# A change to a kernel

A Trainium2 kernel in Tile for eight cores. Each change is traced through the code before it is run; then its result is given, and at the end why.

## The inputs

From the reference program:

~~~python
D_MODEL = 1024
BATCH = 1
SEQ = 512
DEPTH = 2
CTX_LEN = 256
GRID_W = 64
HEAD_DIM = 64
EPS = 1e-6
GDN_HEADS = 4
GDN_DK = 64
GDN_DV = 64
GDN_CONV = 3
GDN_CHUNK = 64
ATT_HEADS = 8
ATT_KV_HEADS = 2
ATT_GROUPS = ATT_HEADS // ATT_KV_HEADS
Q_BLOCK = 128
ROPE_THETA = 10000.0
SC_CH = 256
SC_CONV = 3
MIX_WIDTH = GDN_HEADS * GDN_DV + ATT_HEADS * HEAD_DIM + SC_CH
D_FF = 2816
N_EXPERTS = 8
TOP_K = 2
D_FF_EXPERT = 1408
N_DENSE = (DEPTH + 1) // 2
N_MOE = DEPTH // 2
A_QKV = GDN_HEADS * (2 * GDN_DK + GDN_DV)
A_Z = GDN_HEADS * GDN_DV
_SIZES = (A_QKV, A_Z, 2 * GDN_HEADS, 2 * GDN_HEADS,
          ATT_HEADS * HEAD_DIM, ATT_KV_HEADS * HEAD_DIM, ATT_KV_HEADS * HEAD_DIM,
          SC_CH, SC_CH, SC_CH)
IN_COLS = sum(_SIZES)
SPLIT_IDX = tuple(sum(_SIZES[:i + 1]) for i in range(len(_SIZES) - 1))
kernel_name = "hybrid_parallel_gdn_gqa_shortconv_moe_dit"
F32 = jnp.float32
~~~

The reference program's inputs, by name, type and shape, before any split over the cores:

~~~text
x: bfloat16 [1, 512, 1024]
c: bfloat16 [1, 1024]
ctx: bfloat16 [1, 256, 1024]
c_ctx: bfloat16 [1024]
w_mod: bfloat16 [2, 1024, 6144]
b_mod: bfloat16 [2, 6144]
norm1: bfloat16 [2, 1024]
norm2: bfloat16 [2, 1024]
w_in: bfloat16 [2, 1024, 2576]
conv_a: bfloat16 [2, 3, 768]
a_log: bfloat16 [2, 2, 4]
dt_bias: bfloat16 [2, 2, 4]
gdn_norm: bfloat16 [2, 64]
q_norm: bfloat16 [2, 64]
k_norm: bfloat16 [2, 64]
conv_c: bfloat16 [2, 3, 256]
w_out: bfloat16 [2, 1024, 1024]
ffn_w_gate: bfloat16 [1, 1024, 2816]
ffn_w_up: bfloat16 [1, 1024, 2816]
ffn_w_down: bfloat16 [1, 2816, 1024]
router: bfloat16 [1, 1024, 8]
moe_w_gate: bfloat16 [1, 8, 1024, 1408]
moe_w_up: bfloat16 [1, 8, 1024, 1408]
moe_w_down: bfloat16 [1, 8, 1408, 1024]
norm_f: bfloat16 [1024]
~~~

## The kernel

This version passes the check below. Parts that the changes do not touch are left out, as marked.

~~~python
import ml_dtypes
import numpy as np
import concourse.bass as bass
from concourse import mybir
bf = mybir.dt.bfloat16
f32 = mybir.dt.float32
hf = mybir.dt.float16
i32 = mybir.dt.int32
YS = 1.0 / 64
AF = mybir.ActivationFunctionType
OP = mybir.AluOpType
AX = mybir.AxisListType
G8 = [list(range(8))]
D = 1024
KT = 8
EPS = 1e-6
NB16 = 17
NB32 = 3
NA16 = 5
NA32 = 1
def input_shard_spec():
    mesh = ("core_a", "core_b", "hbm")
    return {
        "w_mod": (None, None, mesh),
        "b_mod": (None, mesh),
        "ffn_w_gate": (None, None, mesh),
        "ffn_w_up": (None, None, mesh),
        "moe_w_gate": (None, mesh, None, None),
        "moe_w_up": (None, mesh, None, None),
        "moe_w_down": (None, mesh, None, None),
    }
def _tables():
    i = np.arange(128)
    I, J = i[:, None], i[None, :]
# ... lines 35 to 80 left out
def kernel(tc, ins, outs):
    nc = tc.nc
    from contextlib import ExitStack
    with ExitStack() as st:
        st.enter_context(tc.manual_schedule(engines={mybir.EngineType.SP}))
        _body(tc, nc, ins, outs, st)
def _body(tc, nc, ins, outs, st):
    from contextlib import ExitStack
    V, S, P, T = nc.vector, nc.scalar, nc.gpsimd, nc.tensor
# ... lines 90 to 96 left out
    mo_d = nc.inline_tensor(mo_np, name="tbl_mo")
    con = st.enter_context(tc.sbuf_pool(name="con", bufs=1))
    wp = st.enter_context(tc.sbuf_pool(name="wp", bufs=1))
    act = st.enter_context(tc.sbuf_pool(name="act", bufs=1))
# ... lines 101 to 105 left out
    def pg_(name):
        return psg.tile([128, 512], f32, name=name, tag="g")
    def pa_(name):
        return psa.tile([128, 512], f32, name=name, tag="a")
    def small(name="small", tag="small"):
        return pss.tile([128, 512], f32, name=name, tag=tag)
    def keep_clock(region, n):
        N = region.shape[-1]
        for _ in range(n):
            last = T.matmul(region, lhsT=CB[:, 0:128], rhs=CB[:, 0:1].to_broadcast([128, N]), start=True, stop=True)
        return last
    pid_s = nc.sync.partition_id()
    pid_g = P.partition_id()
    CB = con.tile([128, 9 * 128], hf, name="CB")
    vrow = con.tile([52, 128], bf, name="vrow")
    crow = con.tile([16, 128], bf, name="crow")
    xt = sta.tile([128, 6, D], bf, name="xt")
    wmod = [None, None]
    def load_x(t):
        nc.sync.dma_start(out=xt[:, t:t + 2, :], in_=ins["x"][0, t * 128:t * 128 + 256].rearrange("(t p) d -> p t d", p=128))
    def load_wmod(l):
        wmod[l] = wp.tile([128, KT, 768], bf, name="wmod", tag="wo") if l == 0 else act.tile([128, KT, 768], bf, name="wmod1", tag="hall")
        for h in range(4):
            if l == 0 and h in (0, 2):
                load_x({0: 0, 2: 2}[h])
            nc.sync.dma_start(out=wmod[l][:, 2 * h:2 * h + 2, :], in_=ins["w_mod"][l].rearrange("(k p) c -> p k c", p=128)[:, 2 * h:2 * h + 2, :])
    S.dma_start(out=CB[:, 0:128], in_=cb_d[:, 0:128])
    P.dma_start(out=vrow[40:52, :], in_=ins["b_mod"].rearrange("l (c p) -> (l c) p", p=128))
    P.dma_start(out=vrow[0:16, :], in_=ins["norm1"].rearrange("l (k p) -> (l k) p", p=128))
    P.dma_start(out=vrow[16:32, :], in_=ins["norm2"].rearrange("l (k p) -> (l k) p", p=128))
    P.dma_start(out=vrow[32:40, :], in_=ins["norm_f"].rearrange("(k p) -> k p", p=128))
    nc.sync.dma_start(out=crow[0:8, :], in_=ins["c"][0].rearrange("(k p) -> k p", p=128))
    nc.sync.dma_start(out=crow[8:16, :], in_=ins["c_ctx"].rearrange("(k p) -> k p", p=128))
    load_wmod(0)
    nc.sync.dma_start(out=xt[:, 4:6, :], in_=ins["ctx"][0].rearrange("(t p) d -> p t d", p=128))
    ident = CB[:, 0:128]
    bones = CB[:, 128:256]
    m16, m32, m64, m128 = (CB[:, (2 + j) * 128:(3 + j) * 128] for j in range(4))
    rotT = CB[:, 768:896]
    selk = CB[0:64, 896:1024]
    selq = CB[0:64, 1024:1152]
    wi_t = [None, None]
    wz_t = [None, None]
    wi_cols = [None]
    def load_win(l, wi=None, sel=slice(0, 11)):
        if wi is None:
            wi = wp.tile([128, KT, 482], bf, name="wi", tag="wi")
        w = ins["w_in"][l]
        src = lambda off, n: w[:, bass.ds(off, n)].rearrange("(k p) c -> p k c", p=128)
        if wi_cols[0] is None:
            head = pid_s % 4
            kv = pid_s // 4
            wi_cols[0] = (
                (416, 1680 + kv * 64, 64),
                (384, 2320 + pid_s * 32, 32),
                (480, 1024 + pid_s, 1),
                (481, 1032 + pid_s, 1),
                (0, 256 + head * 64, 64),
                (64, 512 + head * 64, 64),
                (256, head * 64, 64),
                (320, 1808 + pid_s * 32, 32),
                (352, 2064 + pid_s * 32, 32),
                (128, 1040 + pid_s * 64, 64),
                (192, 1552 + kv * 64, 64),
            )
        for dst, off, n in wi_cols[0][sel]:
            nc.sync.dma_start(out=wi[:, :, dst:dst + n], in_=src(off, n))
        wi_t[l] = wi
        return wi
    def load_wz(l):
        wz = wp.tile([128, KT, 256], bf, name="wz", tag="wz")
        nc.sync.dma_start(out=wz[:], in_=ins["w_in"][l][:, 768:1024].rearrange("(k p) c -> p k c", p=128))
        wz_t[l] = wz
    vec2 = con.tile([32, 128], bf, name="vec2")
    V.memset(vec2[:], 0.0)
    def load_vec2():
        head_g = pid_g % 4
        h64 = head_g * 64
        c32 = pid_g * 32
        for l in range(2):
            P.dma_start(out=vec2[3 * l:3 * l + 3, :].rearrange("j (a b) -> j a b", a=2),
                        in_=ins["conv_a"][l][:, 256:768].rearrange("j (a b) -> j a b", a=2)[:, :, bass.ds(h64, 64)])
            P.dma_start(out=vec2[6 + 3 * l:9 + 3 * l, 0:64], in_=ins["conv_a"][l][:, bass.ds(h64, 64)])
            P.dma_start(out=vec2[16 + 3 * l:19 + 3 * l, 0:32], in_=ins["conv_c"][l][:, bass.ds(c32, 32)])
        P.dma_start(out=vec2[12:14, 0:64], in_=ins["q_norm"][:, :])
        P.dma_start(out=vec2[12:14, 64:128], in_=ins["k_norm"][:, :])
        P.dma_start(out=vec2[14:16, 0:64], in_=ins["gdn_norm"][:, :])
        P.dma_start(out=vec2[14:16, 64:128], in_=ins["gdn_norm"][:, :])
    sc4 = con.tile([128, 4], bf, name="sc4")
    inclT_t = con.tile([128, 128], f32, name="inclT")
    inclT = inclT_t[:]
    MK = con.tile([128, 2, 128], bf, name="MK")
    SG = con.tile([76, 24], bf, name="SG")
    CS = con.tile([128, 2, 768], hf, name="CS")
    cosT, sinT = CS[:, 0, :], CS[:, 1, :]
    oh = con.tile([128, 8], f32, name="oh")
    rt = con.tile([128, KT, 8], bf, name="rt")
    xo = sta.tile([96, D], bf, name="xo")
    def loads_behind_mod(gate):
        y = nc.sync
        wi = load_win(0, None, slice(0, 0))
        g = P.tensor_copy(wi[0:1, 0, 480:481], gate)
        with tc.issue_after(g.ins):
            load_vec2()
        load_win(0, wi, slice(0, 2))
        y.dma_start(out=xo[0:64, :], in_=ins["x"][0, bass.ds(pid_s * 64, 64), :])
        y.dma_start(out=xo[64:96, :], in_=ins["ctx"][0, bass.ds(pid_s * 32, 32), :])
        load_win(0, wi, slice(2, 11))
        y.dma_start(out=CB[:, 128:], in_=cb_d[:, 128:])
        y.dma_start(out=inclT, in_=dm_d[bass.ds((pid_s // 4) * 128, 128), :])
        y.dma_start(out=MK[:], in_=mk_d[bass.ds((pid_s // 4) * 128, 128), :].rearrange("p (a b) -> p a b", a=2))
        y.dma_start(out=SG[:], in_=sg_d[:, :])
        for i, nm in enumerate(("a_log", "dt_bias")):
            y.dma_start(out=sc4[:, 2 * i:2 * i + 2], in_=ins[nm].rearrange("l a b -> (a b) l")[bass.ds(pid_s, 1), :].to_broadcast([128, 2]))
        load_wz(0)
        y.dma_start(out=CS[:], in_=cs_d[:, :].rearrange("p (a b) -> p a b", a=2))
        y.dma_start(out=oh[:], in_=oh_d[bass.ds(pid_s, 1), :].to_broadcast([128, 8]))
        y.dma_start(out=rt[:], in_=ins["router"][0].rearrange("(k p) e -> p k e", p=128))
    wo_t = [None, None]
    def load_wo(l, wo=None):
        if wo is None:
            wo = wp.tile([128, KT, D], bf, name="wo", tag="wo")
        w = ins["w_out"][l]
        nc.sync.dma_start(out=wo[:, 0:2, :], in_=w[0:256].rearrange("(k p) c -> p k c", p=128))
        for k0, nb, r0 in ((2, 4, 256), (6, 2, 768)):
            src = w[r0:r0 + 128 * nb].rearrange("(r b a) c -> r a b c", b=nb, a=16)
            for r in range(8):
                nc.sync.dma_start(out=wo[16 * r:16 * r + 16, k0:k0 + nb, :], in_=src[r])
        wo_t[l] = wo
    identb = con.tile([128, 128], bf, name="identb")
    V.tensor_copy(identb[:], ident)
    epst = con.tile([128, 1], f32, name="epst")
    V.memset(epst[:], EPS)
    onesb = con.tile([128, 128], bf, name="onesb")
    V.memset(onesb[:], 1.0)
    zero = con.tile([128, 1], bf, name="zero")
    V.memset(zero[:], 0.0)
    onesf = con.tile([128, 128], f32, name="onesf")
    P.memset(onesf[:], 1.0)
    identf = con.tile([128, 128], f32, name="identf")
    V.tensor_copy(identf[:], ident)
    tc.keep_in_program_order(S.preload_act_table_set("natural_log_exp_and_others"))
    def tp_small(src, n, name):
        ps = psa.tile([128, 1024], bf, name="tp_" + name, tag="a")
        T.transpose(ps[:, 0:n], src, identb[0:n, 0:n])
        o = con.tile([128, n], f32, name=name)
        V.tensor_copy(o[:], ps[:, 0:n])
        return o
    ct = tp_small(crow[:], 16, "ct")
    sg = con.tile([128, 16], f32, name="sg")
# ... lines 256 to 258 left out
    sT = con.tile([128, KT, 2], hf, name="sT")
# ... lines 260 to 265 left out
    def do_mod(l):
        nonlocal vt
        pt = pg_("modpt")
        for k in range(KT):
            for c in range(6):
                mod_last = T.matmul(pt[:, 2 * c:2 * c + 2], lhsT=wmod[l][:, k, c * 128:(c + 1) * 128], rhs=sT[:, k, :], start=(k == 0 and c == 0), stop=(k == KT - 1 and c == 5))
        if vt is None:
            with tc.issue_after(mod_last.ins):
                vt = tp_small(vrow[:], 52, "vt")
        mine = con.tile([128, 12], f32, name=f"mmine{l}")
        V.tensor_tensor(out=mine[:].rearrange("p (c a) -> p c a", a=2), in0=pt[:, 0:12].rearrange("p (c a) -> p c a", a=2),
                        in1=vt[:, 40 + 6 * l:46 + 6 * l].unsqueeze(2).to_broadcast([128, 6, 2]), op=OP.add)
        return mine
    def share_mod(l, mine):
        full = con.tile([128, 8, 12], f32, name=f"mfull{l}")
        allgather(full[:], mine[:], "R p f -> S p R f")
        mod[l] = full[:].rearrange("p r (c a) -> p (r c) a", a=2)
    def allgather(dst, src, pat):
        with tc.collective(replica_groups=G8, shared_outs=[dst], sems=1) as cc:
            (r,) = cc.sems
            inc = cc.remote_dma_broadcast_einops(dst, src, remote_sem=r, repeat=pat)
            cc.wait_inc(r, inc, acquire=[dst])
    def alltoall(pairs):
        with tc.collective(replica_groups=G8, shared_outs=[d for d, _, _ in pairs], sems=len(pairs)) as cc:
            for sem, (d, s, pat) in zip(cc.sems, pairs):
                inc = cc.remote_dma_broadcast_einops(d, s, remote_sem=sem, rearrange=pat, sizes={"a": 16} if " a)" in pat else None)
                cc.wait_inc(sem, inc, acquire=[d])
    def gain(l, norm, j, name):
        g = con.tile([128, KT, 2], f32, name=name)
        gain.last = V.scalar_tensor_tensor(out=g[:], in0=mod[l][:, j * 8:j * 8 + 8, :], scalar=1.0,
                               in1=norm.unsqueeze(2).to_broadcast([128, KT, 2]), op0=OP.add, op1=OP.mult)
        return g
    mine0 = do_mod(0)
# ... lines 299 to 301 left out
    xT = act.tile([128, KT, 96], f32, name="xT")
    loads_behind_mod(mine0[0:1, 0:1])
    ss = con.tile([128, 6], f32, name="ss")
    rs0 = con.tile([128, 6], f32, name="rs0")
    xn = sta.tile([128, 6, D], hf, name="xn")
    for t in range(6):
        junk = sta.tile([128, D], bf, name="junk", tag=f"junk{t % 2}")
        if t in (3, 5):
            V.scalar_tensor_tensor(out=junk[:], in0=xt[:, t, :], scalar=1.0, in1=xt[:, t, :], op0=OP.mult, op1=OP.mult, accum_out=ss[:, t:t + 1])
        else:
            S.activation(junk[:], xt[:, t, :], AF.Square, accum_out=ss[:, t:t + 1])
        if t % 2:
            with tc.high_priority():
                S.activation(rs0[:, t - 1:t + 1], ss[:, t - 1:t + 1], AF.Ln, scale=1.0 / D, bias=epst[:])
                S.activation(rs0[:, t - 1:t + 1], rs0[:, t - 1:t + 1], AF.Exp, scale=-0.5)
            with ExitStack() as es:
                if t > 1:
                    es.enter_context(tc.issue_after(G0_ins.ins))
                for u in (t - 1, t):
                    V.tensor_scalar_mul(xn[:, u, :], xt[:, u, :], rs0[:, u:u + 1])
    keep_clock(small("warm")[:], 11)
    def norm_mod(l, norm, jsc, jsh, h, nl, ncx, tagname):
        n = nl + ncx
        g = gain(l, norm, jsc, f"g{tagname}")
        sq = act.tile([128, KT, 96], bf, name="nsq", tag="nsq")
        for kk in (slice(0, 4), slice(4, 8)):
            S.activation(sq[:, kk, 0:n], xT[:, kk, 0:n], AF.Square)
        t1 = act.tile([128, KT, 96], f32, name="nt1", tag="nt1")
        parts = [(half, p) for half in range(2) for p in ((V, 4 * half, 4 * half + 3), (P, 4 * half + 3, 4 * half + 4))]
        for half, (eng, k0, k1) in parts:
            for a, lo, m in ((0, 0, nl), (1, nl, ncx)):
                if m:
                    eng.tensor_tensor(out=t1[:, k0:k1, lo:lo + m], in0=xT[:, k0:k1, lo:lo + m], in1=g[:, k0:k1, a:a + 1].to_broadcast([128, k1 - k0, m]), op=OP.mult)
        ps = small("nps")
        for k in range(KT):
            T.matmul(ps[:, 0:n], lhsT=onesb[:], rhs=sq[:, k, 0:n], start=(k == 0), stop=(k == KT - 1))
        rs = act.tile([128, 96], f32, name="nrs", tag="nrs")
        S.activation(rs[:, 0:n], ps[:, 0:n], AF.Ln, scale=1.0 / D, bias=epst[:])
        S.activation(rs[:, 0:n], rs[:, 0:n], AF.Exp, scale=-0.5)
        for half, (eng, k0, k1) in parts:
            K = slice(k0, k1)
            eng.tensor_tensor(out=t1[:, K, 0:n], in0=t1[:, K, 0:n], in1=rs[:, 0:n].unsqueeze(1).to_broadcast([128, k1 - k0, n]), op=OP.mult)
            for a, lo, m in ((0, 0, nl), (1, nl, ncx)):
                if m:
                    norm_mod.last = eng.tensor_tensor(out=h[:, K, lo:lo + m], in0=t1[:, K, lo:lo + m],
                                      in1=mod[l][:, jsh * 8 + k0:jsh * 8 + k1, a:a + 1].to_broadcast([128, k1 - k0, m]), op=OP.add)
    def gather_h(dst, src):
        pieces = [(dst[:, :, 2 * i:2 * i + 2, :], src[:, 2 * i:2 * i + 2, :]) for i in range(4)]
        with tc.collective(replica_groups=G8, shared_outs=[d for d, _ in pieces], sems=4) as cc:
            incs = [cc.remote_dma_broadcast_einops(d, x, remote_sem=cc.sems[i], repeat="R p k f -> S p R k f") for i, (d, x) in enumerate(pieces)]
            for i, (d, _) in enumerate(pieces):
                cc.wait_inc(cc.sems[i], incs[i], acquire=[d])
    def residual(l, j, ps3, nl, ncx, sc=64.0):
        gs = act.tile([128, KT, 2], f32, name="gs", tag="gs", bufs=2)
        V.tensor_scalar_mul(gs[:], mod[l][:, j * 8:j * 8 + 8, :], sc)
        for hh in range(2):
            for a, lo, m in ((0, 0, nl), (1, nl, ncx)):
                if not m:
                    continue
                ks = slice(4 * hh, 4 * hh + 4)
                t = act.tile([128, 4, 64], f32, name="rtmp", tag="rtmp", bufs=2)
                V.tensor_tensor(out=t[:, :, 0:m], in0=ps3[hh][:, :, lo:lo + m],
                                in1=gs[:, 4 * hh:4 * hh + 4, a:a + 1].to_broadcast([128, 4, m]), op=OP.mult)
                V.tensor_tensor(out=xT[:, ks, lo:lo + m], in0=xT[:, ks, lo:lo + m], in1=t[:, :, 0:m], op=OP.add)
    dirv = V.partition_id() // 4
    dirg = pid_g // 4
    dira = S.partition_id() // 4
    FWD = (4, 5, 0, 1, 2, 3)
    BWD = (5, 4, 3, 2, 1, 0)
    def slot(s, d):
        df = BWD[s] - FWD[s]
        return FWD[s] + d * df if df >= 0 else FWD[s] - d * (-df)
    v2t = None
    def mixer(l, hr, hown, hl):
        with tc.sbuf_pool(name=f"mix{l}", bufs=1, reuse_waits="tile") as mp:
            _mixer(l, hr, hown, hl, mp)
    def _mixer(l, hr, hown, hl, mp):
# ... lines 379 to 381 left out
        HALF = ((0, 512), (512, 256))
        def t16(name, np_=128, n=768):
            return mp.tile([np_, n], hf, name=name, tag="t16", bufs=NB16)
        def a16(name, np_=128):
            return mp.tile([np_, 768], hf, name=name, tag="a16", bufs=NA16)
        def proj(M0, M1, n_tok, name, alloc):
            out = []
            for lo, n in HALF:
                if lo >= n_tok:
                    continue
                ps = alloc(name)
                for k in range(KT):
                    T.matmul(ps[0:M1 - M0, 0:n], lhsT=wi[:, k, M0:M1], rhs=hr(k, lo, n), start=(k == 0), stop=(k == KT - 1))
                out.append((ps, lo, n))
            return out
        def proj_part(out, M0, M1, ks):
            for ps, lo, n in out:
                for k in ks:
                    T.matmul(ps[0:M1 - M0, 0:n], lhsT=wi[:, k, M0:M1], rhs=hr(k, lo, n), start=(k == 0), stop=(k == KT - 1))
        def padded(name, np_):
            t = t16(name, np_, 772)
            P.memset(t[:, 0:1], 0.0)
            P.memset(t[:, 513:514], 0.0)
            P.memset(t[:, 770:772], 0.0)
            return t
        def diag3(np_, col, name):
            dg = mp.tile([128, 3, 128], hf, name="dg" + name, tag="dg" + name)
            for j in range(3):
                P.tensor_scalar(out=dg[0:np_, j, 0:np_], in0=CB[0:np_, 0:np_], scalar1=v2t[0:np_, col + j:col + j + 1], scalar2=0.0, op0=OP.mult, op1=OP.add)
            return dg
        def conv(xc, dg, np_, name, n_tok, alloc):
            out = []
            for lo, n in HALF:
                if lo >= n_tok:
                    continue
                off = 0 if lo == 0 else 513
                ps = alloc("cv" + name)
                for j in range(3):
                    T.matmul(ps[0:np_, 0:n], lhsT=dg[0:np_, j, 0:np_], rhs=xc[0:np_, off + j:off + j + n], start=(j == 0), stop=(j == 2))
                out.append((ps, lo, n))
            return out
        def unpad(t, np_, lo, n):
            o = 1 + lo if lo < 512 else 2 + lo
            return t[0:np_, o:o + n]
        if last:
            keep_clock(small("warm")[:], 22)
            outA = [(pg_("psA"), lo, n) for lo, n in HALF]
            outC = [(pg_("psC"), lo, n) for lo, n in HALF if lo < nq]
            for kq in range(2):
                proj_part(outA, 0, 128, range(2 * kq, 2 * kq + 2))
        ab = mp.tile([128, 2, 6], f32, name="ab", tag="ab")
        vch = mp.tile([128, 6, 96], hf, name="vch", tag="vch")
        for tt in range(2):
# ... lines 435 to 437 left out
            for t in range(3):
                for p0, pn, lh in hl(3 * tt + t):
                    for k in range(KT):
                        vab_last = T.matmul(vab3[p0:p0 + pn, t, :], lhsT=lh(k), rhs=wi[:, k, 384:482], start=(k == 0), stop=(k == KT - 1))
            V.tensor_scalar(out=ab[:, 0, ts], in0=vab3[:, :, 96], scalar1=sc4[:, 2 + l:3 + l], scalar2=None, op0=OP.add)
            V.tensor_scalar(out=ab[:, 1, ts], in0=vab3[:, :, 97], scalar1=-1.0, scalar2=None, op0=OP.mult)
            V.tensor_copy(vch[:, ts, :], vab3[:, :, 0:96])
        vtok = vch[:, :, 32:96]
        if not last:
            nonlocal v2t
            with tc.issue_after(vab_last.ins):
                v2t = tp_small(vec2[:], 32, "v2t")
                V.tensor_scalar_mul(v2t[:, 14:16], v2t[:, 14:16], YS)
        with (tc.issue_after(norm_mod.last.ins) if last else ExitStack()):
            dgA, dgQ, dgU = diag3(128, 3 * l, "A"), diag3(64, 6 + 3 * l, "Q"), diag3(32, 16 + 3 * l, "U")
        ea = mp.tile([128, 1], f32, name="ea", tag="ea")
        S.activation(ea[:], sc4[:, l:l + 1], AF.Exp)
        e1 = mp.tile([128, 2, 6], f32, name="e1", tag="e1")
        S.activation(e1[:], ab[:], AF.Abs)
# ... lines 457 to 459 left out
        g6 = lambda name: mp.tile([128, 6], f32, name=name, tag=name)
        be = g6("be")
        S.activation(be[:], e1[:, 1, :], AF.Exp, scale=-1.0)
        la = mp.tile([128, 6], f32, name="la", tag="la")
        V.tensor_scalar(out=la[:], in0=e1[:, 0, :], scalar1=ea[:], scalar2=-1.0, op0=OP.mult, op1=OP.mult)
        gps = small("gps")
        T.matmul(gps[:, 0:6], lhsT=inclT, rhs=la[:], start=True, stop=True)
        T.matmul(gps[:, 8:14], lhsT=onesf[:], rhs=la[:], start=True, stop=True)
        gg = mp.tile([128, 2, 6], f32, name="gg", tag="gg")
# ... lines 469 to 471 left out
        hml = mp.tile([128, 76], bf, name="hml", tag="hml")
        P.memset(hml[:], 0.0)
        res = mp.tile([128, 12], f32, name="res", tag="res", bufs=2)
# ... lines 475 to 478 left out
        gtp = pss.tile([76, 128], bf, name="gtp", tag="small")
        T.transpose(gtp[:], hml[:], identb[:])
        GR = mp.tile([76, 128], bf, name="GR", tag="GR")
# ... lines 482 to 507 left out
        sqk = mp.tile([64, 2, 768], bf, name="sqk", tag="t32", bufs=NB32)
# ... lines 509 to 516 left out
        rsl = mp.tile([128, 768], f32, name="rsl", tag="t32", bufs=NB32)
# ... lines 518 to 530 left out
        def bt(name):
            return mp.tile([128, 6, 128], hf, name=name, tag="t16", bufs=NB16)
        SGb = lambda j, n=128: SG[:, j:j + 1].to_broadcast([76, n])
        p3 = lambda ps, np_=128: ps[0:np_, 0:384].rearrange("p (c i) -> p c i", i=128)
        dN, dT = bt("dN"), bt("dT")
        egb = t16("egb", 64)
        def decay(which, out):
            for h in range(2):
                hs = slice(3 * h, 3 * h + 3)
                ps = pg_("dec")
                T.matmul(p3(ps), lhsT=identb[:], rhs=MK[:, which:which + 1, :].to_broadcast([128, 3, 128]), start=True, stop=False)
                for i in range(3):
                    c = 3 * h + i
# ... lines 544 to 555 left out
        KD = mp.tile([128, 6, 64], hf, name="KD", tag="KD")
        N1, N1T = bt("N1"), bt("N1T")
        HS = (slice(0, 3), slice(3, 6))
        bc3 = lambda m: m.unsqueeze(1).to_broadcast([128, 3, 128])
        for h in range(2):
            ps = pg_("kk")
            for i in range(3):
                kk_last = T.matmul(ch(ps, i), lhsT=ch(kT, 3 * h + i), rhs=ch(kT, 3 * h + i), start=True, stop=True)
            V.tensor_tensor(out=A[:, HS[h], :], in0=p3(ps), in1=dN[:, HS[h], :], op=OP.mult)
            V.tensor_tensor(out=N1[:, HS[h], :], in0=A[:, HS[h], :], in1=bc3(m16), op=OP.mult)
            tps = pss.tile([128, 3, 128], hf, name="tpsA", tag="small")
# ... lines 567 to 570 left out
        def masked(src, m, name):
            t = bt(name)
            for h in range(2):
                P.tensor_tensor(out=t[:, HS[h], :], in0=src[:, HS[h], :], in1=bc3(m), op=OP.mult)
            return t
# ... lines 576 to 608 left out
        def zgroup(a):
            for k in range(KT):
                T.matmul(zps[:, a * 96:a * 96 + 96], lhsT=wz[:, k, a * 128:a * 128 + 128], rhs=hown[:, k, :], start=(k == 0), stop=(k == KT - 1))
        with tc.issue_after(kk_last.ins):
            zgroup(0)
        N4 = lev(N2T, N2, "N4")
        N4T = lev(N2, N2T, "N4T", engs=(V, S))
        with tc.issue_after(kk_last.ins):
            zgroup(1)
        P4 = lev(P2T, N4, "P4", add=(P2,))
        P4T = lev(N4, P2T, "P4T", add=(P2T,), engs=(V, S))
        N8 = lev(N4T, N4, "N8")
        xcU = mp.tile([32, 772], hf, name="xcU", tag="xcU")
# ... lines 622 to 624 left out
        cht = pss.tile([32, 768], hf, name="cht", tag="tp")
        for t in range(6 if not last else 4):
            with tc.issue_after(kk_last.ins):
                T.transpose(cht[:, t * 128:(t + 1) * 128], vch[:, t, 0:32], ident)
        for lo, n in HALF:
            if lo < nq:
                V.tensor_tensor(out=unpad(xcU, 32, lo, n), in0=cht[:, lo:lo + n], in1=ccs[:, lo:lo + n], op=OP.mult)
        X = lev(P4T, N8, "X16", add=(P4,))
        XT = lev(N8, P4T, "X16T", add=(P4T,), engs=(V, S))
        Z = lev(E32, XT, "Z32")
        Y = lev(E32T, X, "Y32", engs=(V, S))
        XT2 = lev(X, Z, "XT32", add=(XT,))
        X = lev(XT, Y, "X32", add=(X,), engs=(V, S))
        XT = XT2
        Z = lev(E64, XT, "Z64")
        XT = lev(X, Z, "XT64", add=(XT,))
        decay(0, dT)
        for h in range(2):
            kvt = pss.tile([128, 3, 128], hf, name="kvt", tag="small")
            for i in range(3):
                T.transpose(kvt[:, i, :], ch(kv, 3 * h + i), ident)
            bc64 = lambda t: t[:, HS[h]].unsqueeze(2).to_broadcast([128, 3, 64])
            V.tensor_tensor(out=R[:, HS[h], 0:64], in0=kvt[:, :, 64:128], in1=bc64(be), op=OP.mult)
            V.tensor_tensor(out=R[:, HS[h], 64:128], in0=kvt[:, :, 0:64], in1=bc64(beg), op=OP.mult)
# ... lines 649 to 651 left out
        UW = lev(XT, W2, "UW", add=(W1,))
        alI = mp.tile([64, 6, 64], f32, name="alI", tag="alI")
        P.tensor_tensor(out=alI[:], in0=identf[0:64, 0:64].unsqueeze(1).to_broadcast([64, 6, 64]), in1=al[0:64, :].unsqueeze(2).to_broadcast([64, 6, 64]), op=OP.mult)
        MB = mp.tile([64, 6, 128], f32, name="MB", tag="t32", bufs=NB32)
        for h in range(2):
# ... lines 657 to 663 left out
        MBo = mp.tile([64, 6, 128], f32, name="MBo", tag="t32", bufs=NB32)
        for s in range(6):
            V.tensor_copy(MBo[:, s:s + 1, :], MB[:, bass.ds(slot(s, dirv), 1), :])
        So = mp.tile([64, 6, 64], f32, name="So", tag="So")
        P.memset(So[:, 0, :], 0.0)
        V.tensor_copy(So[:, 1, :], MBo[:, 0, 64:128])
        for s in range(1, 5):
            sp = small("sp")
            T.matmul(sp[0:64, 0:64], lhsT=MBo[:, s, 0:64], rhs=So[:, s, :], start=True, stop=True)
            V.tensor_tensor(out=So[:, s + 1, :], in0=sp[0:64, 0:64], in1=MBo[:, s, 64:128], op=OP.add)
        Sn = mp.tile([64, 6, 64], hf, name="Sn", tag="Sn")
        for s in range(6):
            P.tensor_copy(Sn[:, bass.ds(slot(s, dirg), 1), :], So[:, s:s + 1, :])
        nt = 64 if last else 96
        Yc = mp.tile([32, 8, nt], hf, name=f"Yc{l}")
        Ya = mp.tile([64, 8, nt], hf, name=f"Ya{l}")
        Yg = mp.tile([64, 8, nt], hf, name=f"Yg{l}")
        qd = t16("qd", 64)
        qe = t16("qe", 64)
        def toks(t, lo, n):
            return t[:, :, 0:64].rearrange("p s f -> p s f") if lo == 0 else t[:, :, 64:96]
        def ysrc(ps, lo, n, np_):
            return ps[0:np_, 0:n].rearrange("p (s f) -> p s f", f=64 if lo == 0 else 32)
        for lo, n in HALF:
# ... lines 688 to 690 left out
            ps = pg_("egp")
            for i, c in enumerate(cs_):
                T.matmul(ps[0:64, i * 128:(i + 1) * 128], lhsT=SGb(c, 64), rhs=GR[:], start=True, stop=True)
            S.activation(egb[:, lo:lo + n], ps[0:64, 0:n], AF.Exp)
            V.tensor_tensor(out=qd[:, lo:lo + n], in0=qT[:, lo:lo + n], in1=egb[:, lo:lo + n], op=OP.mult)
            ps = pg_("qk")
            for i, c in enumerate(cs_):
                T.matmul(ch(ps, i), lhsT=ch(kT, c), rhs=ch(qT, c), start=True, stop=True)
            V.tensor_tensor(out=qkd[:, cs_[0]:cs_[-1] + 1, :], in0=ps[:, 0:n].rearrange("p (c i) -> p c i", i=128), in1=dT[:, cs_[0]:cs_[-1] + 1, :], op=OP.mult)
        for lo, n in HALF:
# ... lines 701 to 703 left out
            qw = pg_("qw")
            for i, c in enumerate(cs_):
                T.matmul(qw[0:64, i * 128:(i + 1) * 128], lhsT=UW[:, c, 64:128], rhs=qkd[:, c, :], start=True, stop=True)
            V.tensor_tensor(out=qe[:, lo:lo + n], in0=qd[:, lo:lo + n], in1=qw[0:64, 0:n], op=OP.subtract)
        for lo, n in HALF:
# ... lines 709 to 711 left out
            op_ = pg_("op")
            for i, c in enumerate(cs_):
                o = op_[0:64, i * 128:(i + 1) * 128]
                T.matmul(o, lhsT=UW[:, c, 0:64], rhs=qkd[:, c, :], start=(i == 0), stop=False)
            for i, c in enumerate(cs_):
                o = op_[0:64, i * 128:(i + 1) * 128]
                T.matmul(o, lhsT=Sn[:, c, :], rhs=qe[:, c * 128:(c + 1) * 128], start=False, stop=(c == cs_[-1]))
            (S.copy if lo else V.tensor_copy)(toks(Yg, lo, n), ysrc(op_, lo, n, 64))
        sqb = mp.tile([128, 768], bf, name="sqb", tag="a16", bufs=NA16)
        xb = a16("xb")
        rsb = mp.tile([128, 768], f32, name="rsb", tag="a32", bufs=NA32)
        xn = a16("xn")
        with tc.issue_after(kk_last.ins):
            psB = proj(128, 256, 768, "psB", pa_)
        for ps, lo, n in psB:
# ... lines 727 to 748 left out
        zc = mp.tile([128, 192], f32, name="zc", tag="zc")
        V.tensor_scalar_max(zc[:], zps[:, 0:192], -80.0)
        zs = mp.tile([128, 2, 96], f32, name="zs", tag="zs")
# ... lines 752 to 756 left out
        Ycr = mp.tile([128, 2, nt], hf, name=f"Ycr{l}")
        Yar = mp.tile([128, 4, nt], hf, name=f"Yar{l}")
        Ygr = mp.tile([64, 8, nt], hf, name=f"Ygr{l}")
        spread = "R (b a) S f -> S (R a) b f"
        yp = mp.tile([128, 2, 96], hf, name="yp", tag="yp")
        hold = {}
        def first_exchange():
            alltoall([(Ycr[:], Yc[:], spread), (Ygr[:], Yg[:], "R p S f -> S p R f")])
            og = mp.tile([128, 2, 96], f32, name="og", tag="og")
            ygv = Ygr[:].rearrange("p (d a b) f -> p d b a f", d=2, b=2)
            for b in range(2):
                hold["og"] = V.tensor_tensor(out=og[64 * b:64 * b + 64, :, 0:nt], in0=ygv[:, 0, b], in1=ygv[:, 1, b], op=OP.add)
            sqo = mp.tile([128, 2, 96], bf, name="sqo", tag="sqo")
            hold["sqo"] = S.activation(sqo[:, :, 0:nt], og[:, :, 0:nt], AF.Square)
            return og, sqo
        def second_half(og, sqo):
            pso = small("pso")
            hold["pso"] = T.matmul(pso[:, 0:2 * nt], lhsT=bones, rhs=sqo[:, :, 0:nt], start=True, stop=True)
            ro = mp.tile([128, 2, 96], f32, name="ro", tag="ro")
            S.activation(ro[:, :, 0:nt], pso[:, 0:2 * nt].rearrange("p (h n) -> p h n", n=nt), AF.Ln, scale=1.0 / 64, bias=epst[:])
            S.activation(ro[:, :, 0:nt], ro[:, :, 0:nt], AF.Exp, scale=-0.5)
            V.scalar_tensor_tensor(out=og[:, :, 0:nt], in0=og[:, :, 0:nt], scalar=v2t[:, 14 + l:15 + l], in1=zs[:, :, 0:nt], op0=OP.mult, op1=OP.mult)
            V.tensor_tensor(out=yp[:, :, 0:nt], in0=og[:, :, 0:nt], in1=ro[:, :, 0:nt], op=OP.mult)
        def scores(qt):
            lat = qt < 4
            mx = mp.tile([128, 8], f32, name="mx", tag="mx", bufs=4)
            parts = HALF if lat else HALF[1:]
            sps = []
            for j, (lo, n) in enumerate(parts):
                sp = pa_("sc")
                T.matmul(sp[:, 0:n], lhsT=aq[:, qt * 128:(qt + 1) * 128], rhs=ak[:, lo:lo + n], start=True, stop=True)
# ... lines 788 to 793 left out
            pr = a16("pr")
            for j, (lo, n) in enumerate(parts):
                S.activation(pr[:, lo:lo + n], sps[j][:, 0:n], AF.Exp, scale=0.125, bias=mx[:, 2:3], accum_out=mx[:, 4 + j:5 + j])
            if lat:
# ... lines 798 to 800 left out
        def probs(qt, lat, sps, mx, pr):
            kts = range(0 if lat else 4, 6)
            tp = pss.tile([128, 6, 128], hf, name="tpP", tag="tp")
            for kt in kts:
                T.transpose(tp[:, kt, :], pr[:, kt * 128:(kt + 1) * 128], ident)
            PT = mp.tile([128, 6, 128], hf, name="PT", tag="PT", bufs=2)
            S.copy(PT[:, kts[0]:6, :], tp[:, kts[0]:6, :])
            return qt, lat, sps, mx, PT, kts
        def outp(qt, lat, sps, mx, PT, kts):
            ov = sps[-1][:, 256:320]
            for kt in kts:
                T.matmul(ov, lhsT=PT[:, kt, :], rhs=vtok[:, kt, :], start=(kt == kts[0]), stop=(kt == 5))
            ot = mp.tile([128, 64], hf, name="ot", tag="ot", bufs=2)
            S.mul(ot[:], ov, mx[:, 6:7])
            otp = pss.tile([64, 128], hf, name="otp", tag="tp")
            T.transpose(otp[:], ot[:], ident)
            if lat:
                S.mul(Ya[:, 2 * qt:2 * qt + 2, 0:64], otp[:].rearrange("p (s f) -> p s f", f=64), YS)
            else:
                S.mul(Ya[:, 4 * qt - 16:4 * qt - 12, 64:96], otp[:].rearrange("p (s f) -> p s f", f=32), YS)
        NQT = nq // 128
        st1, st2 = {}, {}
        def behind(*names):
            es = ExitStack()
            for n in names:
                es.enter_context(tc.issue_after(hold[n].ins))
            return es
        if l == 0:
            load_wmod(1)
        for i in range(NQT + 2):
# ... lines 831 to 837 left out
            if i == 4:
                second_half(*fe)
            if l == 0 and i == 5:
                mine1[0] = do_mod(1)
            if i >= 2:
                with behind(*(("sqo", "pso") if i == NQT + 1 else ())):
                    outp(*st2[i - 2])
        with behind(*(("pso",) if last else ())):
            keep_clock(small("warm")[:], 2 if last else 5)
        wo = wo_t[l]
        pv = [pg_(f"po{i}")[:, 0:384].rearrange("p (m n) -> p m n", n=96) for i in range(2)]
        for m in range(8):
            for i, (k, y) in enumerate(((6, Ycr[:, 0, :]), (7, Ycr[:, 1, :]), (0, yp[:, 0, 0:nt]), (1, yp[:, 1, 0:nt]))):
                T.matmul(pv[m // 4][:, m % 4, 0:nt], lhsT=wo[:, k, m * 128:(m + 1) * 128], rhs=y, start=(i == 0 and m % 4 == 0), stop=False)
        alltoall([(Yar[:], Ya[:], spread)])
        for m in range(8):
            for b in range(4):
                po_last[0] = T.matmul(pv[m // 4][:, m % 4, 0:nt], lhsT=wo[:, 2 + b, m * 128:(m + 1) * 128], rhs=Yar[:, b, :], start=False, stop=(b == 3 and m % 4 == 3))
        residual(l, 2, pv, 64, 0 if last else 32)
    hT = act.tile([128, KT, 768], hf, name="hT", tag="hall")
    for a, lo, ts in ((0, 0, range(4)), (1, 512, range(4, 6))):
        n = 128 * len(ts)
        for k in range(KT):
            pool_, tag = ((psg, "g"), (psa, "a"))[k % 2]
            ps = pool_.tile([128, 512], hf, name="xtp", tag=tag)
            for i, t in enumerate(ts):
                xtp_last = T.transpose(ps[:, i * 128:(i + 1) * 128], xn[:, t, k * 128:(k + 1) * 128], ident)
            if k % 3 == 1:
                S.activation(hT[:, k, lo:lo + n], ps[:, 0:n], AF.Identity, scale=G0[:, k, a:a + 1], bias=mod[0][:, k, a:a + 1])
            else:
                hT_last = V.tensor_scalar(out=hT[:, k, lo:lo + n], in0=ps[:, 0:n], scalar1=G0[:, k, a:a + 1], scalar2=mod[0][:, k, a:a + 1], op0=OP.mult, op1=OP.add)
    ho = act.tile([128, KT, 96], hf, name="ho0", tag="ho", bufs=2)
    P.tensor_copy(ho[:, :, 0:64], hT[:, :, bass.ds(pid_g * 64, 64)])
    P.tensor_copy(ho[:, :, 64:96], hT[:, :, bass.ds(pid_g * 32 + 512, 32)])
    with tc.issue_after(hT_last.ins), tc.issue_after(xtp_last.ins):
        ps = pss.tile([128, KT, 96], bf, name="xop", tag="small")
        for k in range(KT):
            T.transpose(ps[:, k, :], xo[:, k * 128:(k + 1) * 128], identb[0:96, 0:96])
        S.copy(xT[:], ps[:])
    start.close()
    FF = wp.tile([128, 2, KT, 352], bf, name="FF", tag="FF")
    FD = [None]
    def later():
        nc.sync.dma_start(out=FF[:, 0], in_=ins["ffn_w_gate"][0].rearrange("(k p) c -> p k c", p=128))
        nc.sync.dma_start(out=FF[:, 1], in_=ins["ffn_w_up"][0].rearrange("(k p) c -> p k c", p=128))
        load_wo(0)
        FD[0] = wp.tile([128, 22, D], bf, name="FD", tag="ffb")
        wd = ins["ffn_w_down"][0]
        for m in range(2):
            nc.sync.dma_start(out=FD[0][:, 8 * m:8 * m + 8, :], in_=wd.rearrange("(r c) d -> c r d", r=8)[m * 128:m * 128 + 128])
        for r in range(8):
            nc.sync.dma_start(out=FD[0][16 * r:16 * r + 16, 16:22, :], in_=wd[352 * r + 256:352 * r + 352].rearrange("(b a) d -> a b d", a=16))
    po_last, mine1 = [None], [None]
    mixer(0, lambda k, lo, n: hT[:, k, lo:lo + n], ho, lambda t: [(0, 128, lambda k: hT[:, k, t * 128:(t + 1) * 128])])
    h2 = act.tile([128, KT, 96], hf, name="h2", tag="ho", bufs=2)
    norm_mod(0, n2(0), 4, 3, h2, 64, 32, "n2l0")
    ha = act.tile([128, 8, KT, 96], hf, name="ha", tag="hall")
    gather_h(ha[:], h2[:])
    share_mod(1, mine1[0])
    wi1 = wp.tile([128, KT, 482], bf, name="wi", tag="wi")
# ... lines 898 to 903 left out
    ft = fp_.tile([128, 3, 768], hf, name="ft")
    fr = fp_.tile([128, 22, 96], hf, name="fr")
    keep_clock(small("warm")[:], 13)
    for m in range(3):
        M = 128 if m < 2 else 96
        pgu = [(pg_("pg"), pg_("pu")), (pa_("pg"), pa_("pu"))]
        order = [(kq, hh) for kq in range(4) for hh in range(2)] if m == 0 else [(kq, hh) for hh in range(2) for kq in range(4)]
        for kq, hh in order:
            for w, ps in enumerate(pgu[hh]):
                for k in range(2 * kq, 2 * kq + 2):
                    T.matmul(ps[0:M, 0:384], lhsT=FF[:, w, k, m * 128:m * 128 + M], rhs=ha[:, 4 * hh:4 * hh + 4, k, :], start=(k == 0), stop=(k == KT - 1))
        for hh in range(2):
            sgt = fp_.tile([128, 384], f32, name="sgt", bufs=3)
# ... lines 917 to 921 left out
    for i in range(2):
        for ks in (range(16), range(16, 22)):
            for mo in range(4 * i, 4 * i + 4):
                for k in ks:
                    T.matmul(pdv[i][:, mo % 4, :], lhsT=FD[0][:, k, mo * 128:(mo + 1) * 128], rhs=fr[:, k, :], start=(k == 0 and mo % 4 == 0), stop=(k == 21 and mo % 4 == 3))
    residual(0, 5, pdv, 64, 32)
    fst.close()
    tc.keep_in_program_order(S.preload_act_table_set("natural_log_exp_and_others"))
    h1 = act.tile([128, KT, 96], hf, name="h1", tag="ho", bufs=2)
    norm_mod(1, n1(1), 1, 0, h1, 64, 32, "n1l1")
    hb = act.tile([128, 8, KT, 96], hf, name="hb", tag="hall")
    gather_h(hb[:], h1[:])
    MG = wp.tile([128, 2, KT, 1408], bf, name="MG", tag="ffb")
    P.tensor_copy(MG[0:1, 0, 0, 0:1], hb[0:1, 0, 6, 0:1])
    nc.sync.dma_start(out=MG[:, 0], in_=ins["moe_w_gate"][0, 0].rearrange("(k p) c -> p k c", p=128))
    nc.sync.dma_start(out=MG[:, 1], in_=ins["moe_w_up"][0, 0].rearrange("(k p) c -> p k c", p=128))
    def hr1(k, lo, n):
        if lo < 512:
            return hb[:, lo // 64:(lo + n) // 64, k, 0:64]
        lo -= 512
        return hb[:, lo // 32:(lo + n) // 32, k, 64:96]
    def hl1(t):
        if t < 4:
            return [(64 * j, 64, lambda k, r=2 * t + j: hb[:, r, k, 0:64]) for j in range(2)]
        return [(32 * j, 32, lambda k, r=4 * (t - 4) + j: hb[:, r, k, 64:96]) for j in range(4)]
    mixer(1, hr1, h1, hl1)
    mpool = st.enter_context(tc.sbuf_pool(name="moe", bufs=1, reuse_waits="tile"))
    hm = mpool.tile([128, 4, D], bf, name="hm")
    MT = mpool.tile([128, 644], hf, name="MT")
    am = mpool.tile([128, 11, 512], bf, name="am")
    yT = mpool.tile([128, 4, D], bf, name="yT")
    part = mpool.tile([128, 4, 8, 2, 64], bf, name="part")
    rd = mpool.tile([128, 4, 8, 128], bf, name="rd")
    MD = mpool.tile([128, 11, D], bf, name="MD")
    Sel = wp.tile([128, 4, 512], bf, name="Sel", tag="FF")
    nc.sync.dma_start(out=MT[:], in_=mo_d[:, :])
    iota1, tri = MT[:, 0:512], MT[:, 512:640]
    gs = act.tile([128, KT, 2], f32, name="gs", tag="gs", bufs=2)
    V.tensor_scalar_mul(gs[:], mod[1][:, 40:48, :], 1.0 / YS)
    h3 = act.tile([128, KT, 64], hf, name="h3", tag="ho", bufs=2)
    norm_mod(1, n2(1), 4, 3, h3, 64, 0, "n2l1")
    ht = mpool.tile([64, D], bf, name="ht")
    for i in range(2):
        ps = pss.tile([64, 512], hf, name="htp", tag=("small", "tp")[i])
# ... lines 966 to 971 left out
    rk = lambda name, *sh: mpool.tile([64, *sh], f32, name=name)
    rk2 = lambda name, *sh: mpool.tile([128, *sh], f32, name=name)
# ... lines 974 to 993 left out
    P.tensor_copy(MD[0:1, 0, 0:1], hm[0:1, 0, 512:513])
    nc.sync.dma_start(out=MD[:], in_=ins["moe_w_down"][0, 0].rearrange("(k p) c -> p k c", p=128))
    ce8, ce, msk = rk2("ce8", 4, 8), rk2("ce", 4), mpool.tile([128, 5], hf, name="msk")
    V.memset(msk[:, 4:5], 0.0)
    V.tensor_tensor(out=ce8[:], in0=combs[:], in1=oh[:].unsqueeze(1).to_broadcast([128, 4, 8]), op=OP.mult)
    V.tensor_reduce(out=ce[:], in_=ce8[:], axis=AX.X, op=OP.add)
    V.tensor_scalar(out=msk[:, 0:4], in0=ce[:], scalar1=0.0, scalar2=None, op0=OP.is_gt)
    pps = pa_("pos")
    T.matmul(pps[:, 0:5], lhsT=tri, rhs=msk[:], start=True, stop=False)
    for b in range(4):
        pos_last = T.matmul(pps[:, b + 1:5], lhsT=onesb[:], rhs=msk[:, b:b + 1].to_broadcast([128, 4 - b]), start=False, stop=(b == 3))
    cnt = mpool.tile([1, 7], f32, name="cnt")
    cnti = mpool.tile([1, 7], i32, name="cnti")
# ... lines 1007 to 1009 left out
    c0 = V.tensor_copy(cnti[0:1, 0:1], cnt[0:1, 0:1])
    with tc.issue_after(c0.ins):
        for b in range(4):
            sel_done = V.tensor_scalar(out=Sel[:, b, :], in0=iota1, scalar1=posm[:, b:b + 1], scalar2=None, op0=OP.is_equal)
    with tc.issue_after(sel_done.ins):
        V.tensor_scalar(out=cnt[0:1, 1:4], in0=MT[0:1, 641:644], scalar1=-1.0, scalar2=None, op0=OP.add)
        V.tensor_scalar(out=cnt[0:1, 1:4], in0=cnt[0:1, 1:4], scalar1=cnt[0:1, 0:1], scalar2=None, op0=OP.is_lt)
# ... lines 1017 to 1019 left out
    EPE, EDV = mybir.EngineType.PE, mybir.EngineType.DVE
# ... lines 1021 to 1024 left out
    rv = [None] + [V.shape_register(j) for j in range(3)]
    keep_clock(small("warm")[:], 6)
    with tc.issue_after(pos_last.ins):
        keep_clock(small("warm")[:], 3)
    n0 = load(0, 512, EPE)
    set0 = T.move_shape([rp[0]], [[(1, n0)]])
    hsel = act.tile([128, KT, 512], bf, name="hsel", tag="hall")
    pers = [pg_("m0"), pg_("m1"), pa_("m2"), pa_("m3")]
    for p in pers:
        T.matmul(p[:], lhsT=zero[:].to_broadcast([128, 128]), rhs=zero[:].to_broadcast([128, 512]), start=True, stop=True)
    SelT = wp.tile([128, 4, 512], bf, name="SelT", tag="wz")
    yF = wp.tile([128, KT, 512], bf, name="yF", tag="wo")
    dg = mpool.tile([128, 4, 128], hf, name="dg")
    wt = mpool.tile([128, 4, 2], bf, name="wt")
    wlo = rk2("wlo", 4)
    wsl = mpool.tile([128, 4], f32, name="wsl")
    pst = mpool.tile([128, 512], hf, name="pst")
    evac = lambda i: S.copy if i % 2 else V.tensor_copy
    with tc.issue_after(set0.ins):
# ... lines 1044 to 1048 left out
        for m in range(11):
            if m == 3:
                with tc.issue_after(sel_last.ins):
                    nj = [load(j, 512, EPE, EDV) for j in range(1, 4)]
                    ni = [load(j, 128, EPE) for j in range(4, 7)]
# ... lines 1054 to 1063 left out
            sgt = mpool.tile([128, 512], f32, name="sgm", bufs=2)
            S.activation(sgt[:], pp[0][:], AF.Silu)
            V.scalar_tensor_tensor(out=am[:, m, :], in0=pp[1][:], scalar=YS, in1=sgt[:], op0=OP.mult, op1=OP.mult)
            if m == 0:
                with tc.issue_after(sel_done.ins):
                    V.tensor_tensor(out=dg[:], in0=ident.unsqueeze(1).to_broadcast([128, 4, 128]), in1=posm[:].unsqueeze(2).to_broadcast([128, 4, 128]), op=OP.mult)
                pb = small("posb")
                T.matmul(pb[:], lhsT=onesb[:], rhs=dg[:].rearrange("p t i -> p (t i)"), start=True, stop=True)
                V.tensor_copy(pst[:].rearrange("p (r b a) -> p b r a", r=8, b=4), pb[:].rearrange("p (b r a) -> p b r a", b=4, r=8))
                V.tensor_copy(wt[:, :, 0], ce[:])
                V.tensor_tensor(out=wlo[:], in0=ce[:], in1=wt[:, :, 0], op=OP.subtract)
                V.tensor_copy(wt[:, :, 1], wlo[:])
                wps = small("wps", "tp")
                iop = mpool.tile([128, 4], f32, name="iop")
                V.tensor_copy(iop[:], MT[:, 640:644])
# ... lines 1079 to 1083 left out
                wsa = mpool.tile([128, 4, 2], f32, name="wsa")
                V.tensor_copy(wsa[:], wpv)
                sel_last = V.tensor_tensor(out=wsl[:], in0=wsa[:, :, 0], in1=wsa[:, :, 1], op=OP.add)
    with ExitStack() as dyn:
        dyn.enter_context(tc.issue_after(set1.ins))
        dyn.enter_context(tc.issue_after(set2.ins))
        for mo in range(KT):
            ps = pers[(mo + 2) % 4]
# ... lines 1092 to 1094 left out
        def slots(hh):
            for b in range(4):
                ps = (psg, psa)[b % 2].tile([128, 512], f32, name="ysl", tag="ga"[b % 2])
# ... lines 1098 to 1108 left out
        def scatter(hh):
            for i in range(4):
                mo = 4 * hh + i
                ps = pers[(mo + 2) % 4]
                T.matmul(ps[:], lhsT=yT[:, 0, mo * 128:(mo + 1) * 128], rhs=SelT[:, 0, :], start=True, stop=False)
                for b in range(1, 4):
                    T.matmul(ps[:].shape_from_register(rp[b]), lhsT=yT[:, b, mo * 128:(mo + 1) * 128], rhs=SelT[:, b, :].shape_from_register(rp[b]), start=False, stop=(b == 3))
                pd, pv = part[:, mo // 2, :, mo % 2, :], ps[:].rearrange("p (s f) -> p s f", f=64)
                if i % 2:
                    S.mul(pd, pv, gs[:, mo, 0:1])
                else:
                    V.tensor_scalar(out=pd, in0=pv, scalar1=gs[:, mo, 0:1], scalar2=None, op0=OP.mult)
# ... lines 1121 to 1129 left out
    sq = act.tile([128, KT, 96], bf, name="fsq", tag="nsq")
    yb = mpool.tile([128, KT, 64], bf, name="yb")
    fp = pss.tile([64, D], bf, name="fp", tag="tp")
# ... lines 1133 to 1149 left out
    rs = act.tile([128, 96], f32, name="frs", tag="nrs")
    S.activation(rs[0:64, 0:1], fps[0:64, 0:1], AF.Ln, scale=1.0 / D, bias=epst[0:64, :])
    S.activation(rs[0:64, 0:1], rs[0:64, 0:1], AF.Exp, scale=-0.5)
    yo = mpool.tile([64, D], bf, name="yo")
    V.tensor_scalar_mul(yo[:, 0:512], fp[:, 0:512], rs[0:64, 0:1])
    S.mul(yo[:, 512:1024], fp[:, 512:1024], rs[0:64, 0:1])
    yall = wp.tile([64, 2, 8, 512], bf, name="yall", tag="wo")
# ... lines 1157 to 1163 left out
~~~

## The check

Each version is built for the chip and then run in the instruction-level simulator with its race detector on. The run must end, and the outputs must be finite and agree with the reference within bounds. A version can fail by a data race, a semaphore race, a deadlock, NaN or inf, wrong values, a read of memory that it has not written, or a refusal by the build. The simulator fills memory that was never written with NaN and refuses most reads of bytes that still belong to an earlier tile. Tile gives a tile its slot at its first write; tiles of one tag take their slots in the order in which the code first writes them, while other ready work may be reordered; a deadlock over slots is found when the kernel is built. The race detector takes semaphore waits and drains, with what follows from them, as order. Queue order serves between TensorE's matmuls and transposes, except in the row-tile case below; on another engine it does not order a compute instruction's write after an earlier compute instruction's read, whatever the distance. It also counts as data races, when nothing orders them, two engines on one PSUM bank and 32-partition quadrant, reads included; two matmuls from different row tiles of one tiling mode into one bank and quadrant; and two Pool instructions in which different Q7 cores both read or both write the same 16 partitions, the cores being counted from each operand's start partition. A wait on an engine's compute instruction covers its earlier compute instructions. Most reads of SBUF or PSUM bytes last written under another tensor's name are refused, padding included.

## Change 1, to the kernel above

~~~diff
--- before.py
+++ after.py
@@ -136,7 +136,10 @@
     P.dma_start(out=vrow[32:40, :], in_=ins["norm_f"].rearrange("(k p) -> k p", p=128))
     nc.sync.dma_start(out=crow[0:8, :], in_=ins["c"][0].rearrange("(k p) -> k p", p=128))
     nc.sync.dma_start(out=crow[8:16, :], in_=ins["c_ctx"].rearrange("(k p) -> k p", p=128))
+    sc4 = con.tile([128, 4], bf, name="sc4")
     load_wmod(0)
+    for i, nm in enumerate(("a_log", "dt_bias")):
+        nc.sync.dma_start(out=sc4[:, 2 * i:2 * i + 2], in_=ins[nm].rearrange("l a b -> (a b) l")[bass.ds(pid_s, 1), :].to_broadcast([128, 2]))
     nc.sync.dma_start(out=xt[:, 4:6, :], in_=ins["ctx"][0].rearrange("(t p) d -> p t d", p=128))
     ident = CB[:, 0:128]
     bones = CB[:, 128:256]
@@ -178,20 +181,22 @@
         wz_t[l] = wz
     vec2 = con.tile([32, 128], bf, name="vec2")
     V.memset(vec2[:], 0.0)
-    def load_vec2():
+    def load_vec2(part):
         head_g = pid_g % 4
         h64 = head_g * 64
         c32 = pid_g * 32
-        for l in range(2):
+        for l in (part,):
             P.dma_start(out=vec2[3 * l:3 * l + 3, :].rearrange("j (a b) -> j a b", a=2),
                         in_=ins["conv_a"][l][:, 256:768].rearrange("j (a b) -> j a b", a=2)[:, :, bass.ds(h64, 64)])
             P.dma_start(out=vec2[6 + 3 * l:9 + 3 * l, 0:64], in_=ins["conv_a"][l][:, bass.ds(h64, 64)])
             P.dma_start(out=vec2[16 + 3 * l:19 + 3 * l, 0:32], in_=ins["conv_c"][l][:, bass.ds(c32, 32)])
+        if part == 0:
+            return
         P.dma_start(out=vec2[12:14, 0:64], in_=ins["q_norm"][:, :])
         P.dma_start(out=vec2[12:14, 64:128], in_=ins["k_norm"][:, :])
         P.dma_start(out=vec2[14:16, 0:64], in_=ins["gdn_norm"][:, :])
         P.dma_start(out=vec2[14:16, 64:128], in_=ins["gdn_norm"][:, :])
-    sc4 = con.tile([128, 4], bf, name="sc4")
+    load_vec2(0)
     inclT_t = con.tile([128, 128], f32, name="inclT")
     inclT = inclT_t[:]
     MK = con.tile([128, 2, 128], bf, name="MK")
@@ -206,7 +211,7 @@
         wi = load_win(0, None, slice(0, 0))
         g = P.tensor_copy(wi[0:1, 0, 480:481], gate)
         with tc.issue_after(g.ins):
-            load_vec2()
+            load_vec2(1)
         load_win(0, wi, slice(0, 2))
         y.dma_start(out=xo[0:64, :], in_=ins["x"][0, bass.ds(pid_s * 64, 64), :])
         y.dma_start(out=xo[64:96, :], in_=ins["ctx"][0, bass.ds(pid_s * 32, 32), :])
@@ -215,8 +220,6 @@
         y.dma_start(out=inclT, in_=dm_d[bass.ds((pid_s // 4) * 128, 128), :])
         y.dma_start(out=MK[:], in_=mk_d[bass.ds((pid_s // 4) * 128, 128), :].rearrange("p (a b) -> p a b", a=2))
         y.dma_start(out=SG[:], in_=sg_d[:, :])
-        for i, nm in enumerate(("a_log", "dt_bias")):
-            y.dma_start(out=sc4[:, 2 * i:2 * i + 2], in_=ins[nm].rearrange("l a b -> (a b) l")[bass.ds(pid_s, 1), :].to_broadcast([128, 2]))
         load_wz(0)
         y.dma_start(out=CS[:], in_=cs_d[:, :].rearrange("p (a b) -> p a b", a=2))
         y.dma_start(out=oh[:], in_=oh_d[bass.ds(pid_s, 1), :].to_broadcast([128, 8]))
@@ -315,7 +318,7 @@
                 S.activation(rs0[:, t - 1:t + 1], ss[:, t - 1:t + 1], AF.Ln, scale=1.0 / D, bias=epst[:])
                 S.activation(rs0[:, t - 1:t + 1], rs0[:, t - 1:t + 1], AF.Exp, scale=-0.5)
             with ExitStack() as es:
-                if t > 1:
+                if t > 3:
                     es.enter_context(tc.issue_after(G0_ins.ins))
                 for u in (t - 1, t):
                     V.tensor_scalar_mul(xn[:, u, :], xt[:, u, :], rs0[:, u:u + 1])
@@ -861,11 +864,18 @@
             pool_, tag = ((psg, "g"), (psa, "a"))[k % 2]
             ps = pool_.tile([128, 512], hf, name="xtp", tag=tag)
             for i, t in enumerate(ts):
+                if (a, k, i) == (0, 0, 2):
+                    with tc.issue_after(xtp_last.ins):
+                        keep_clock(small("warm")[:], 6)
                 xtp_last = T.transpose(ps[:, i * 128:(i + 1) * 128], xn[:, t, k * 128:(k + 1) * 128], ident)
-            if k % 3 == 1:
+            if k % 3 == 1 or (a and k == 5):
                 S.activation(hT[:, k, lo:lo + n], ps[:, 0:n], AF.Identity, scale=G0[:, k, a:a + 1], bias=mod[0][:, k, a:a + 1])
             else:
                 hT_last = V.tensor_scalar(out=hT[:, k, lo:lo + n], in0=ps[:, 0:n], scalar1=G0[:, k, a:a + 1], scalar2=mod[0][:, k, a:a + 1], op0=OP.mult, op1=OP.add)
+            for kk, nf in (((0, 5), 5), ((1, 1), 1), ((1, 3), 1), ((1, 5), 1)):
+                if (a, k) == kk:
+                    with tc.issue_after(xtp_last.ins):
+                        keep_clock(small("warm")[:], nf)
     ho = act.tile([128, KT, 96], hf, name="ho0", tag="ho", bufs=2)
     P.tensor_copy(ho[:, :, 0:64], hT[:, :, bass.ds(pid_g * 64, 64)])
     P.tensor_copy(ho[:, :, 64:96], hT[:, :, bass.ds(pid_g * 32 + 512, 32)])
~~~

### Trace

1. Hunks in order.
- Hunk 1 creates `sc4` (pool `con`, [128, 4] bf16) before `load_wmod(0)`. Its two SP DMAs now sit between `load_wmod(0)` and the `xt[:, 4:6, :]` load.
- Hunk 2 gives `load_vec2` an argument `part`, runs layer `part` only, returns early for 0, drops the old `sc4` line and calls `load_vec2(0)` at once. It touches `vec2` and the Pool queue.
- Hunk 3 calls `load_vec2(1)` behind the gate copy `g`.
- Hunk 4 removes the old `sc4` DMAs.
- Hunk 5 turns `t > 1` into `t > 3` on the `issue_after(G0_ins.ins)` edge of the `xn` writes.
- Hunk 6 adds `keep_clock(small("warm")[:], n)` at five places in the `hT` loop (`pss`, tag "small"), and moves the evacuation for a=1, k=5 from VectorE to ScalarE.

2. `sc4`: does every name it needs exist, and who writes it before the first read? `con` and `pid_s` are assigned above the new line. i=0 writes `sc4[:, 0:2]` from `a_log`, i=1 writes `sc4[:, 2:4]` from `dt_bias`, so all four columns on 128 partitions are written. The source view is 8 rows by 2 columns, and row `pid_s` (0 to 7) is inside it. The readers, `sc4[:, 2 + l:3 + l]` and `sc4[:, l:l + 1]`, are in `_mixer`, which closes over the same tile. Tile derives the read-after-DMA wait from the access. Same dtype on both sides means no cast, so HWDGE is legal, as before.

3. SP is under `manual_schedule`, so the code's order is its issue order. Could the earlier `sc4` DMAs block something they need? They write a fresh tile and read only an input and `pid_s`, so they wait on no compute. The `xt[:, 4:6, :]` load behind them is delayed. The removed block carried no explicit wait; its neighbours `SG` and `wz` do not depend on it.

4. `vec2`: do the two calls together cover the old set? Part 0 runs l=0: rows 0:3 (128 columns), rows 6:9 columns 0:64, rows 16:19 columns 0:32, then returns. Part 1 runs l=1: rows 3:6, 9:12 columns 0:64, 19:22 columns 0:32, then rows 12:14 and 14:16 in two halves each. That is the former ten DMAs, each once. Bytes not covered, such as rows 6:12 columns 64:128 and rows 22:32, hold zeros from `V.memset(vec2[:], 0.0)`.

5. Can the early part-0 DMAs land before that memset and be wiped out? The memset precedes the call in the code, and both write `vec2`, so Tile tracks the write-after-write and makes the Pool issue wait for VectorE. The memset itself has no input to wait for. Part-0 and part-1 DMAs cover disjoint rows, so no order between them is needed, though the Trainium skill's DMA page says the same queue would not give one. The reader `tp_small(vec2[:], 32, "v2t")` accesses all of it and so waits for all ten.

6. Losing the gate `g` for part 0: did it protect data? `g` writes `wi[0:1, 0, 480:481]`, which `vec2` never touches; the edge only held Pool's issue back. `pid_g` is assigned near the top, so `head_g`, `h64` and `c32` can be formed at the new place. The name `part` is a parameter there and does not collide with the later `part` tile.

7. `xn`: the branch runs at t = 1, 3, 5. Before, t = 3 and 5 carried the edge; now only 5. Are the data dependencies of u = 2, 3 still met? `V.tensor_scalar_mul(xn[:, u, :], xt[:, u, :], rs0[:, u:u + 1])` reads `rs0` columns 2:4 from the ScalarE Exp and `xt` from its DMA, both accesses Tile tracks, and does not read G0. The definition of `G0_ins` is left out, but removing an ordering edge cannot create a cycle. Readers of `G0` are the evacuations, which depend on it directly.

8. First `keep_clock`: the condition is (a, k, i) = (0, 0, 2). `xtp_last` was set at i = 0 and i = 1, so it is defined, and the edge points to the second transpose. The six matmuls write [128, 512] fp32, 2048 bytes, exactly one bank. The operands are fp16: `CB[:, 0:128]` and `CB[:, 0:1]` broadcast to 512 columns. Those CB bytes come from the first Scalar-queue DMA. The later `CB[:, 128:]` DMA is disjoint.

9. Does `start=True` clear bits under a half-filled `xtp` tile? The page on PSUM in the Trainium skill limits the clearing to the 2 KiB bank containing the output. "warm" is a `pss` tile, while `xtp` is in `psg` or `psa`, and PSUM tiles are padded to a bank, so they do not share one. The transposes do not accumulate either. All are full 128-row operands, so no different row tiles are involved.

10. Slots of tag "small": the count is in left-out lines. In code order come the old "warm" (11), then five new ones: (0,0,2) with 6, (0,5) with 5, (1,1), (1,3), (1,5) with 1 each, then "xop". Can one of these hold a slot for something that needs a later "small"? Each "warm" has only TensorE accessors and is released after its last matmul. Its predecessors are `CB` and an `xtp` transpose. That transpose needs an "a" or "g" slot, freed by evacuations that need `G0` and `mod[0]`, none of which reads a "small" tile in the printed lines. Even with one slot, the chain runs forward: warm, xtp, warm, xop. "xop" waits on `hT_last` and `xtp_last`, both after the last warm's edge, so no cycle appears.

11. A previous tile in the same slot: if it was read by another engine, Tile's release holds the first warm matmul until that reader is done. No engine reads the warm results, so unread garbage cannot reach an output.

12. Evacuation: a=0 sends k = 1, 4, 7 to ScalarE; a=1 sends 1, 4, 5, 7. For a=1, k=5: `S.activation(hT[:, 5, 512:768], ps[:, 0:256], AF.Identity, scale=G0[:, 5, 1:2], bias=mod[0][:, 5, 1:2])` gives in*scale + bias, the same affine as the VectorE form. Pointers are [128, 1] fp32, PSUM input and fp16 SBUF output are legal. `hT_last` is still set last at a=1, k=6, since 7 % 3 == 1 takes ScalarE.

13. Is a (pair, engine) bank conflict possible at k=5? The tile comes from `psa`, and one ScalarE reader follows the TensorE writes through Tile's semaphore. The next write to that slot waits for its release.

14. Weighing: no space changes, since `sc4` only moves. The riskiest new accesses are the early part-0 DMAs into `vec2`, closed by the tracked write-after-write on `V.memset(vec2[:], 0.0)`, and the extra "small" tiles, closed by their having only TensorE accessors and a forward chain. The remaining doubt rests on left-out lines and the unseen slot count. The forecast is that the version passes.

Verdict before the run: it passes the check (chance of passing: 91 in 100).

### Result

The version passed the check.

## Why change 1 passed

A near version read memory that it had not written, or went out of bounds:

~~~text
concourse.bass_interp.WorkerFailure: Worker process crashed during simulation: 1 (exit code 1), 2 (exit code 1), 3 (exit code 1), 4 (exit code 1), 5 (exit code 1), 6 (exit code 1), 7 (exit code 1), 8 (exit code 1)
Worker 1 raised RuntimeError: Attempt to read data for sbuf tensor hT_316 (id: 45) accessed memory that's partially uninitialized
(The other workers' errors are in this exception's `raised`, and on stderr.)
~~~

From that version to this one:

~~~diff
--- before.py
+++ after.py
@@ -873,8 +873,8 @@
             else:
                 hT_last = V.tensor_scalar(out=hT[:, k, lo:lo + n], in0=ps[:, 0:n], scalar1=G0[:, k, a:a + 1], scalar2=mod[0][:, k, a:a + 1], op0=OP.mult, op1=OP.add)
-            for kk, n in (((0, 5), 4),):
+            for kk, nf in (((0, 5), 5), ((1, 1), 1), ((1, 3), 1), ((1, 5), 1)):
                 if (a, k) == kk:
                     with tc.issue_after(xtp_last.ins):
-                        keep_clock(small("warm")[:], n)
+                        keep_clock(small("warm")[:], nf)
     ho = act.tile([128, KT, 96], hf, name="ho0", tag="ho", bufs=2)
     P.tensor_copy(ho[:, :, 0:64], hT[:, :, bass.ds(pid_g * 64, 64)])
~~~

The easiest place to break was the new inner loop placed inside the `k` loop of the `hT` fill. That loop body uses `n = 128 * len(ts)`, set once per `a`, and every later `k` evacuates with `hT[:, k, lo:lo + n]` and `ps[:, 0:n]`. Python's `for` rebinds its target in the enclosing scope, on every trip and whether or not the `if` matches.

The near version wrote `for kk, n in (((0, 5), 4),):`. After k = 0 that left n = 4, so for k = 1 to 7 only four columns of `hT` were written: 0:4 for a = 0 and 512:516 for a = 1. Only k = 0 got its full 512 and 256 columns, because `n` is set again before the `k` loop. The later reads, such as `ho` and the projections through `hT[:, k, lo:lo + n]`, span unwritten columns. This agrees with the message that a read of `hT_316` "accessed memory that's partially uninitialized"; the message does not name the reading instruction.

In this version the target is `nf`, in `for kk, nf in (((0, 5), 5), ((1, 1), 1), ((1, 3), 1), ((1, 5), 1)):`. So `n` stays 512 for a = 0 and 256 for a = 1, and all 768 columns of each `k` are written. The rule comes from the Python code, and the message shows its effect.

The trace in hindsight. The forecast was right, but no step asks whether the new loop rebinds `n`, the fault the near version had. Step 12 comes nearest: it writes `hT[:, 5, 512:768]` and `ps[:, 0:256]`, which presuppose n = 256, without naming `nf`. Steps 4, 5 and 7 soundly close the `vec2` and `xn` questions.

One clause of step 10 is false: "xop" does not wait on `hT_last`. `issue_after` orders only the block's instructions on the engine of the instruction it is given; `hT_last` is a VectorE instruction, and the printed block holds only TensorE transposes and a ScalarE copy, so only the `xtp_last` edge takes effect. The step's conclusion stands without it, since that edge points past the last warm's transpose. Step 10 did not see the slot count for tag "small", nor step 7 the left-out definition of `G0_ins`; neither conclusion rested on them. The pass settles, for this build and simulation, that no slot deadlock arises from the added warm tiles and that the moved `sc4` and `vec2` loads are ordered. What it says of the chip is not run.

To carry over. When a change adds an inner loop to an unrolled Python kernel loop, check that its target names do not rebind a variable, such as an extent, that later trips of the outer loop still use in slices.
